# A change to a kernel

A Trainium2 kernel in raw Bass. Each change is traced through the code before it is run; then its result is given, and at the end why.

## The inputs

From the reference program:

~~~python
D_MODEL = 1024
BATCH = 1
SEQ = 512
DEPTH = 2
GRID_W = 64
CTX_LEN = 256
HEAD_DIM = 64
ROPE_THETA = 10000.0
EPS = 1e-6
Q_BLOCK = 128
NEG = -1e30
A_HEADS = 4
A_DQK = 64
A_DV = 2 * A_DQK
B_HEADS = 8
B_KV_HEADS = 2
B_DH = 64
WINDOW = 128
C_HEADS = 8
C_Q_RANK = 256
C_KV_RANK = 128
C_NOPE = 64
C_ROPE = 32
C_DV = 64
D_HEADS = 4
D_DK = 64
D_DV = 128
D_GATE_RANK = 16
D_GATE_TAU = 16.0
D_CHUNK = 64
P_HEADS = 8
P_NKEYS = 128
P_EXPERTS = P_NKEYS * P_NKEYS
P_DKEY = 256
P_TOPK = 16
P_TOK_BLOCK = 128
EVEN_SIZES = (A_HEADS * 2 * A_DQK, A_HEADS * 2 * A_DQK, A_HEADS * A_DV,
              B_HEADS * B_DH, B_KV_HEADS * B_DH, B_KV_HEADS * B_DH)
ODD_SIZES = (C_Q_RANK, C_KV_RANK, C_ROPE,
             D_HEADS * D_DK, D_HEADS * D_DK, D_HEADS * D_DV, D_GATE_RANK, D_GATE_RANK, D_HEADS * D_DV)
EVEN_IN = sum(EVEN_SIZES)
ODD_IN = sum(ODD_SIZES)
kernel_name = "hybrid_diffusion_diffattn_swa_mla_gla_peer"
F32 = jnp.float32
~~~

The reference program's inputs, by name, type and shape:

~~~text
x: float32 [1, 512, 1024]
c: float32 [1, 1024]
ctx: float32 [1, 256, 1024]
c_ctx: float32 [1024]
w_mod: float32 [2, 1024, 6144]
b_mod: float32 [2, 6144]
norm1: float32 [2, 1024]
norm2: float32 [2, 1024]
e_w_in: float32 [1, 1024, 2304]
e_w_out: float32 [1, 1024, 1024]
a_qn: float32 [1, 64]
a_kn: float32 [1, 64]
a_lq1: float32 [1, 64]
a_lk1: float32 [1, 64]
a_lq2: float32 [1, 64]
a_lk2: float32 [1, 64]
a_gn: float32 [1, 128]
b_qn: float32 [1, 64]
b_kn: float32 [1, 64]
b_sink: float32 [1, 8]
o_w_in: float32 [1, 1024, 1984]
o_w_out: float32 [1, 1024, 1024]
c_gq: float32 [1, 256]
c_gkv: float32 [1, 128]
c_wq_up: float32 [1, 256, 768]
c_wkv_up: float32 [1, 128, 1024]
c_qn: float32 [1, 96]
c_kn: float32 [1, 96]
d_wg_f: float32 [1, 16, 256]
d_bg_f: float32 [1, 256]
d_wg_b: float32 [1, 16, 256]
d_bg_b: float32 [1, 256]
d_gn: float32 [1, 128]
p_wq: float32 [2, 1024, 2048]
p_keys: float32 [2, 8, 2, 128, 128]
p_u: float32 [2, 16384, 1024]
p_v: float32 [2, 16384, 1024]
~~~

## The kernel

This version passes the check below. Parts that the changes do not touch are left out, as marked.

~~~python
from contextlib import ExitStack, contextmanager
import numpy as np
import concourse.bass as bass
from concourse import mybir
P = 128
D = 1024
KC = D // P
CTX, SEQ = 256, 512
CT, XT = CTX // P, SEQ // P
NT = CT + XT
TOK = NT * P
BANK = 512
# ... lines 13 to 22 left out
C_HEADS, C_NOPE, C_ROPE, C_DV = 8, 64, 32, 64
# ... lines 24 to 48 left out
class Stage:
# ... lines 50 to 58 left out
    def sb(self, name, shape, dt=F32):
        return self.ctx.enter_context(self.nc.sbuf_tensor(f"{self.name}_{name}", shape, dt))
# ... lines 61 to 63 left out
    def pool_dma_sems(self, m, name, n):
        return [m.ctx.enter_context(self.nc.semaphore(f"{self.name}_{name}{i}")) for i in range(n)]
# ... lines 66 to 70 left out
    def put(self, slot, item):
        self.items.setdefault(slot, []).append(item)
# ... lines 73 to 128 left out
def start(nc, m, a):
    with Stage(nc, "mod") as s:
# ... lines 131 to 137 left out
        with nc.Block() as block:
# ... lines 139 to 144 left out
            def _(act):
# ... lines 146 to 154 left out
                act.dma_start(m.ident[:, :], a["ident"]).then_inc(streams_loaded, 16)
# ... lines 156 to 203 left out
def modulated_norm(nc, m, name, vec, tiles, h_of, prefetch=None, keep=None):
    with Stage(nc, name) as s:
# ... lines 206 to 208 left out
        turned, copied, scaled, kept = s.sem("turned"), s.sem("copied"), s.sem("scaled"), s.sem("kept")
        with nc.Block() as block:
# ... lines 211 to 248 left out
            def _(pe):
                for n, t in enumerate(tiles):
# ... lines 251 to 253 left out
                    for k in range(KC):
                        tr = pe.transpose(m.ps[:, 2 * (n % 2) + k // 4, (k % 4) * P:(k % 4 + 1) * P],
                                          h_of(t)[:, k * P:(k + 1) * P], m.ident[:, :])
                    tr.then_inc(turned, 1)
# ... lines 258 to 349 left out
class InWeights:
# ... lines 351 to 355 left out
    def load(self, sp, n):
        for half in range(2):
            c = 2 * self.ORDER[n] + half
            if c < EVEN_IN // 256:
                sp.dma_start(self.w[:, n % 2, half].rearrange("p k n -> p (k n)"), self.src[c]).then_inc(self.loaded[n % 2], 16)
# ... lines 361 to 387 left out
        scaled, near_ready, rotated, copied = s.sem("scaled"), s.sem("near_ready"), s.sem("rotated"), s.sem("copied")
# ... lines 389 to 509 left out
class Turns:
    def __init__(self, m, s, bank):
        self.m, self.bank = m, bank
# ... lines 513 to 516 left out
        self.turned, self.copied = s.sem("part_turned"), s.sems("part_copied", 2)
        self.rest_turned, self.rest_copied = s.sem("rest_turned"), s.sem("rest_copied")
        self.at = {"turn": Table(), "copy": Table()}
        for n in range(len(self.rest)):
            self.at["turn"].put(3 + 6 * n, n)
            self.at["copy"].put(5 + 6 * n, n)
    def turn(self, pe, part, bank):
        x, blocks = part
        for j in range(blocks):
            tr = pe.transpose(self.m.ps[:, bank, j * P:(j + 1) * P], x[:, j * P:(j + 1) * P], self.m.ident[:, :])
        return tr
    def begin_tensor(self, pe):
        for n, part in enumerate(self.first):
            self.turn(pe, part, n).then_inc(self.turned, 1)
# ... lines 531 to 537 left out
    def tensor(self, pe, slot):
        for n in self.at["turn"](slot):
            if n:
                pe.wait_ge(self.rest_copied, n)
            self.turn(pe, self.rest[n], self.bank).then_inc(self.rest_turned, 1)
# ... lines 543 to 547 left out
class HeadUnits:
    def __init__(self, m, s, units, begin, probs, probsT, width, s_bank, s_banks, t_bank, o_bank):
        self.m, self.units, self.probs, self.probsT = m, units, probs, probsT
# ... lines 551 to 553 left out
        self.turned, self.copied, self.valued, self.taken = (s.sem(x) for x in ("turned", "copied", "valued", "taken"))
        self.width, self.split, self.splits = width, s.sem("split"), 0
        self.S = m.ps[:, s_bank:s_bank + s_banks, :].rearrange("p b n -> p (b n)").rearrange("p (c n) -> p c n", c=2)
        self.T, self.O = m.ps[:, t_bank, :], m.ps[:, o_bank, 0:P]
        names = ("score", "find", "exp", "mix", "turn", "copy", "value", "take")
# ... lines 559 to 561 left out
        for n, (t, i) in enumerate(units):
            b, a_head = begin[n], i < A_HEADS
            parts = [(0 if a_head else c, j) for c in range(1 if a_head else 2) for j in range(len(self.blocks(n)))]
            assert n == 0 or b + 4 > last_turn
            self.at["score"].put(b, n)
            self.at["find"].put(b + 3, n)
            self.at["exp"].put(b + 4, n)
# ... lines 569 to 574 left out
            for first in range(0, len(parts), 4):
                r = len(self.rounds)
                self.rounds.append((n, parts[first:first + 4]))
                for name, d in (("turn", 0), ("copy", 2), ("value", 2)):
# ... lines 579 to 581 left out
            self.at["take"].put(at + 2, n)
# ... lines 583 to 602 left out
        both = banks[0] & banks[1]
# ... lines 604 to 606 left out
    def tensor(self, pe, slot):
        m, KV = self.m, self.m.KV
        for r in self.at["value"](slot):
# ... lines 610 to 612 left out
            if n and r == self.first_round[n]:
                pe.wait_ge(self.taken, n)
            for x, (c, j) in enumerate(parts):
                vals = slice(VA + i * P, VA + (i + 1) * P) if i < A_HEADS else slice(VB + c * B_DH, VB + (c + 1) * B_DH)
                cols = slice(0, A_DV) if i < A_HEADS else slice(c * B_DH, (c + 1) * B_DH)
                mm = pe.matmul(self.O[:, cols], self.probsT[:, r % 2, x * P:(x + 1) * P], KV[:, self.blocks(n)[j], vals],
                               start=(j == 0), stop=(j == last), skip_group_check=True)
            mm.then_inc(self.valued, 1)
        for r in self.at["turn"](slot):
# ... lines 622 to 628 left out
            for x, (c, j) in enumerate(parts):
                tr = pe.transpose(self.T[:, x * P:(x + 1) * P], self.probs[:, c, j * P:(j + 1) * P], m.ident[:, :])
            tr.then_inc(self.turned, 1)
        for n in self.at["score"](slot):
# ... lines 633 to 646 left out
    def vector(self, dve, slot):
        m = self.m
        for n in self.at["take"](slot):
# ... lines 650 to 664 left out
            o.then_inc(self.taken, 1)
        for n in self.at["mix"](slot):
            w = len(self.blocks(n)) * P
            p0, p1 = self.probs[:, 0, 0:w], self.probs[:, 1, 0:w]
# ... lines 669 to 676 left out
        for n in self.at["find"](slot):
# ... lines 678 to 695 left out
    def scalar(self, act, slot):
        m = self.m
        for r in self.at["copy"](slot):
# ... lines 699 to 702 left out
            act.copy(self.probsT[:, r % 2, 0:wide], self.T[:, 0:wide]).then_inc(self.copied, 1)
        for n in self.at["exp"](slot):
# ... lines 705 to 709 left out
            if n >= 2:
                act.wait_ge(self.taken, n - 1)
            for c in range(2):
                e = act.activation(self.probs[:, c, 0:w], self.S[:, c, 0:w], ACT.Exp, bias=self.bias[:, n % 2, c:c + 1],
# ... lines 714 to 719 left out
def context_attention(nc, m, a):
    with Stage(nc, "ca") as s, Stage(nc, "ca0") as s0, Stage(nc, "ca1") as s1:
        mods, turns = Modulation(m, a, s, 1, [0, 1, 2], 8, (0,)), Turns(m, s, 1)
        heads = []
        for t, st in enumerate((s0, s1)):
            heads.append(HeadUnits(m, st, [(t, i) for i in range(2 * A_HEADS)], [12 * n + 6 * t for n in range(2 * A_HEADS)],
                                   st.sb("probs", [P, 2, CT * P]), st.sb("probsT", [P, 2, BANK]), CT * P, 2 + t, 1, 4 + 2 * t, 5 + 2 * t))
# ... lines 727 to 764 left out
def latents(nc, m, a, soft, silu):
    QW, KVW, GW, HN = C_HEADS * C_DQ, C_HEADS * (C_NOPE + C_DV), 2 * G_HEADS * G_DK, C_HEADS
    with Stage(nc, "lt") as s:
# ... lines 768 to 794 left out
        with nc.Block() as block:
            @block.sync
            def _(sp):
                half = GW // 2
# ... lines 799 to 804 left out
                sp.dma_start(gate_bias[:, 0:half], rows(a["d_bg_f"])).then_inc(loaded, 16)
                sp.dma_start(gate_bias[:, half:GW], rows(a["d_bg_b"])).then_inc(loaded, 16)
                sp.wait_ge(cleared, 1)
                sp.dma_start(wg[0:G_RANK, 0:half], a["d_wg_f"][0]).then_inc(loaded, 16)
                sp.dma_start(wg[G_RANK:2 * G_RANK, half:GW], a["d_wg_b"][0]).then_inc(loaded, 16)
            @block.tensor
            def _(pe):
                def turn(t):
# ... lines 813 to 816 left out
                    for n, (c, w) in enumerate(cols):
                        tr = pe.transpose(m.ps[0:w, 0, n * P:(n + 1) * P], m.Z[:, t, c:c + w], m.ident[:, :])
                    tr.then_inc(turned, 1)
# ... lines 820 to 838 left out
                turn(0)
                pe.wait_ge(loaded, 96)
                for t in range(NT):
                    if t + 1 < NT:
                        turn(t + 1)
                    up(t)
            @block.scalar
            def _(act):
# ... lines 847 to 856 left out
                def square(t):
# ... lines 858 to 861 left out
                    act.copy(m.V[:, t, :].rearrange("p (h d) -> p h d", h=HN),
                             kv_heads(t)[:, :, C_NOPE:C_NOPE + C_DV])
# ... lines 864 to 980 left out
class SoonUnits:
    PITCH = 14
    def __init__(self, m, s, first, s_bank, t_bank, o_bank):
        self.m = m
        self.probs = s.sb("probs", [P, 2, NT * P])
        self.top, self.bias, self.den, self.rec = (s.sb(x, [P, 2]) for x in ("top", "bias", "den", "rec"))
        (self.turned, self.copied, self.scored, self.biased, self.exped, self.normed, self.valued, self.taken) = (
            s.sem(x) for x in ("turned", "copied", "scored", "biased", "exped", "normed", "valued", "taken"))
        self.kq = [m.H[0:C_DQ, 2 + r, 0:BANK] for r in range(2)]
        self.probsT = [m.H[:, r, 0:BANK] for r in range(2)]
        self.oT = m.hT[:, 0:4, :]
        self.S = m.ps[:, s_bank:s_bank + 2, :].rearrange("p b n -> p (b n)")[:, 0:NT * P]
        self.T, self.o_bank = m.ps[:, t_bank, :], o_bank
        self.at = {name: Table() for name in ("prepare", "k_copy", "score", "find", "exp", "norm", "turn", "copy", "value", "take")}
        put = lambda name, slot, item: self.at[name].put(slot, item)
        for h in range(C_HEADS):
            b = first + self.PITCH * h
            ready = 0 if h == 0 else b - self.PITCH + 7
            for r in range(2):
                put("prepare", ready + r, (h, r))
                put("k_copy", ready + r + 1, (h, r))
            for x in range(2):
                for name, d in (("score", 0), ("find", 1), ("exp", 3), ("norm", 4)):
                    put(name, b + 4 * x + d, 2 * h + x)
            for i, d in enumerate((5, 9, 11)):
                put("turn", b + d, (h, i))
                put("copy", b + d + 1, (h, i))
                put("value", b + d + 2, (h, i))
            put("take", b + 14, h)
# ... lines 1010 to 1016 left out
    def half(self, h):
        return slice((h % 2) * C_DV, (h % 2 + 1) * C_DV)
    def tensor(self, pe, slot):
        m, K = self.m, C_DQ
        for u in self.at["score"](slot):
# ... lines 1022 to 1029 left out
        for h, r in self.at["prepare"](slot):
# ... lines 1031 to 1033 left out
            for n in range(4):
                tr = pe.transpose(self.T[0:K, n * P:(n + 1) * P], src[4 * r + n], m.ident[:, :])
            tr.then_inc(self.turned, 1)
        for h, i in self.at["turn"](slot):
            pe.wait_ge(self.normed, 2 * h + (1 if i == 0 else 2))
            pe.wait_ge(self.copied, self.turned_at(h, i))
            for n, (x, j) in enumerate(self.blocks(i)):
                tr = pe.transpose(self.T[:, n * P:(n + 1) * P], self.probs[:, x, j * P:(j + 1) * P], m.ident[:, :])
            tr.then_inc(self.turned, 1)
        for h, i in self.at["value"](slot):
            pe.wait_ge(self.copied, self.turned_at(h, i) + 1)
            if h and i == 0:
                pe.wait_ge(self.taken, h)
            for n, (x, j) in enumerate(self.blocks(i)):
                mm = pe.matmul(m.ps[self.half(h), self.o_bank, x * P:(x + 1) * P], m.V[:, j, h * C_DV:(h + 1) * C_DV],
                               self.probsT[(3 * h + i) % 2][:, n * P:(n + 1) * P],
                               start=(j == 0), stop=(j == NT - 1), skip_group_check=True)
            mm.then_inc(self.valued, 1)
    def vector(self, dve, slot):
        m = self.m
        for u in self.at["find"](slot):
# ... lines 1055 to 1059 left out
        for u in self.at["norm"](slot):
# ... lines 1061 to 1064 left out
            dve.tensor_scalar(self.probs[:, u % 2, :], self.probs[:, u % 2, :], self.rec[:, c], None, ALU.mult).then_inc(self.normed, 1)
        for h in self.at["take"](slot):
            dve.wait_ge(self.valued, 3 * h + 3)
            dve.tensor_copy(self.oT[self.half(h), h // 2, :], m.ps[self.half(h), self.o_bank, 0:2 * P]).then_inc(self.taken, 1)
    def scalar(self, act, slot):
        for u in self.at["exp"](slot):
# ... lines 1071 to 1074 left out
            act.activation(self.probs[:, u % 2, :], self.S, ACT.Exp, bias=self.bias[:, c], scale=C_DQ ** -0.5,
                           accum_out=self.den[:, c]).then_inc(self.exped, 1)
        for h, r in self.at["k_copy"](slot):
# ... lines 1078 to 1080 left out
            act.copy(self.kq[r], self.T[0:C_DQ, :]).then_inc(self.copied, 1)
        for h, i in self.at["copy"](slot):
# ... lines 1083 to 1085 left out
            act.copy(self.probsT[(3 * h + i) % 2], self.T).then_inc(self.copied, 1)
class LinearUnits:
# ... lines 1088 to 1090 left out
    def __init__(self, m, a, s, bank, soft, silu):
# ... lines 1092 to 1100 left out
        self.bank = bank
# ... lines 1102 to 1106 left out
        self.at = {name: Table() for name in ("gate", "silu", "sums", "exps", "scale", "turn", "copy", "kv", "update", "product",
                                              "mask", "output", "out_take", "root", "finish")}
        put = lambda name, slot, item: self.at[name].put(slot, item)
        put("gate", self.GATE, 0)
        b = self.SUMS
        for t in range(NT):
# ... lines 1113 to 1115 left out
            if t >= CT:
                put("turn", b + 8, t - CT)
# ... lines 1118 to 1145 left out
    def tensor(self, pe, slot):
        m, KW = self.m, self.KW
        A, B, C, _ = self.banks()
# ... lines 1149 to 1163 left out
        for x in self.at["turn"](slot):
            pe.wait_ge(self.scaled, CT + x + 1)
            for n in range(4):
                d, c = n // 2, n % 2 * P
                pe.transpose(A[:, n * P:(n + 1) * P], self.up[:, d, c:c + P], m.ident[:, :])
                tr = pe.transpose(B[:, n * P:(n + 1) * P], self.down[:, d, c:c + P], m.ident[:, :])
            tr.then_inc(self.turned, 1)
# ... lines 1171 to 1215 left out
    def vector(self, dve, slot):
# ... lines 1217 to 1263 left out
        for _ in self.at["finish"](slot):
# ... lines 1265 to 1267 left out
            for x in range(XT):
                for h in range(G_HEADS):
                    c = slice(C_HEADS * C_DV + h * G_DV, C_HEADS * C_DV + (h + 1) * G_DV)
                    dve.scalar_tensor_tensor(out=m.H[:, x, c], in0=m.H[:, x, c], scalar=self.ss[:, x, h:h + 1],
                                             in1=m.Z[:, CT + x, DR + h * G_DV:DR + (h + 1) * G_DV], op0=ALU.mult, op1=ALU.mult)
    def scalar(self, act, slot):
        m = self.m
        A, B, C, _ = self.banks()
        both = lambda x: x.rearrange("p (d n) -> p d n", d=2)
# ... lines 1277 to 1293 left out
        for x in self.at["out_take"](slot):
# ... lines 1295 to 1299 left out
            act.copy(m.H[:, x, C_HEADS * C_DV:D].rearrange("p (a b v) -> p b a v", b=2, v=G_DV),
# ... lines 1301 to 1347 left out
def expert_numbers(dve, m, layer, t, best, pos, at_, iota, hot, posf, part, partf, num, shift, total, shifted, chosen, exped):
# ... lines 1349 to 1359 left out
    for half in range(2):
        dve.tensor_tensor(hot, iota.unsqueeze(1).broadcast_to([P, SLOTS, TOPK]),
                          partf[:, half, :].unsqueeze(2).broadcast_to([P, SLOTS, TOPK]), ALU.is_equal)
        dve.drain()
        dve.tensor_tensor(h4, h4, halves[:, :, half, :].unsqueeze(2).broadcast_to([P, PH, TOPK, TOPK]), ALU.mult)
        dve.drain()
        dve.tensor_reduce(num[:, half, :], hot, AX.X, ALU.add)
# ... lines 1367 to 1383 left out
def first_choice(nc, m, a, layer, tiles, stream, w_out, first, src_of, h_of, grouped=False):
# ... lines 1385 to 1390 left out
    with Stage(nc, f"fc{layer}") as s:
# ... lines 1392 to 1409 left out
        q_done, qT_ready, scored, taken, claimed = (s.sem(x) for x in ("q_done", "qT_ready", "scored", "taken", "claimed"))
# ... lines 1411 to 1416 left out
        with nc.Block() as block:
# ... lines 1418 to 1442 left out
            def _(pe):
                def turn(n):
                    if grouped:
                        pe.wait_ge(o_ready, n + 1)
                    for k in range(first, KC):
                        tr = pe.transpose(m.ps[:, 2 * n + k // 4, (k % 4) * P:(k % 4 + 1) * P],
                                          src_of(tiles[n])[:, k * P:(k + 1) * P], m.ident[:, :])
                    tr.then_inc(o_turned, 1)
# ... lines 1451 to 1463 left out
                def hturn(n):
                    pe.wait_ge(h_ready, n + 1)
                    for k in range(KC):
                        tr = pe.transpose(m.ps[:, 2 * n + k // 4, (k % 4) * P:(k % 4 + 1) * P],
                                          h_of(tiles[n])[:, k * P:(k + 1) * P], m.ident[:, :])
                    tr.then_inc(h_turned, 1)
# ... lines 1470 to 1479 left out
                def score(u):
# ... lines 1481 to 1483 left out
                    else:
                        pe.wait_ge(taken, u - 1)
                    pe.matmul(m.ps[:, 6 + u % 2, 0:P], qT[:, u % 2, :], w_q[u % RING][:, KC * P:(KC + 1) * P],
                              start=True, stop=True).then_inc(scored, 1)
                for n in range(2):
                    turn(n)
# ... lines 1490 to 1492 left out
                for u in range(NU):
                    query(u)
                    if u:
                        score(u - 1)
                    if u == HTURN:
                        hturn(1)
                score(NU - 1)
            @block.scalar
            def _(act):
# ... lines 1502 to 1515 left out
                def score(u):
                    act.wait_ge(scored, u + 1)
                    dst = sc if u < NH else later
                    act.copy(dst[:, u % NH, :], m.ps[:, 6 + u % 2, 0:P]).then_inc(taken, 1)
# ... lines 1520 to 1530 left out
                for u in range(NU):
                    query(u)
                    if u:
                        score(u - 1)
# ... lines 1535 to 1539 left out
                score(NU - 1)
            @block.vector
            def _(dve):
# ... lines 1543 to 1548 left out
                def norm(n):
# ... lines 1550 to 1577 left out
                norm(0)
                gated(1, 0, BANK, 3)
                gated(1, BANK, D, 4)
                norm(1)
                for h in range(0, NH, 4):
                    dve.wait_ge(taken, h + 4)
# ... lines 1584 to 1597 left out
class LateScores:
    NH = 2 * PH
    def __init__(self, m, a, s, layer, groups, outs, out_slots, begin, pace, turned_of, q_banks, score_banks, place=None):
# ... lines 1601 to 1614 left out
        self.at = {name: Table() for name in ("load", "query", "query_copy", "score", "score_copy", "store")}
        self.copied = {}
        self.buffer = []
        last_use = []
        for g in range(len(groups)):
            for c in range(outs):
                self.add_item(out_slots[g][c], last_use)
            for hh in range(NH):
                u, slot = g * NH + hh, begin[g] + int(pace[g] * hh)
# ... lines 1624 to 1630 left out
                self.at["score"].put(scored, u)
# ... lines 1632 to 1661 left out
    def begin(self, sp):
# ... lines 1663 to 1675 left out
    def tensor(self, pe, slot):
        m = self.m
        nq, ns = len(self.q_banks), len(self.score_banks)
        for u in self.at["score"](slot):
# ... lines 1680 to 1728 left out
class LatentMixer:
    LOAD = 5
    def __init__(self, m, a, s, place, groups, begin, post, pace):
# ... lines 1732 to 1745 left out
        self.heads = HeadUnits(m, s, units, begin, s.sb("probs", [P, 2, NT * P]), s.sb("probsT", [P, 2, BANK]), NT * P, 2, 3, 5, 6)
        put = lambda name, slot, item: self.at[name].put(slot, item)
# ... lines 1748 to 1785 left out
    def begin(self, sp):
        m = self.m
        sp.dma_start(self.shift[:, :], rows(m.mods[0, 0:1, 3 * D:4 * D])).then_inc(self.vec_loaded, 16)
        self.late.begin(sp)
# ... lines 1790 to 1802 left out
    def tensor(self, pe, slot):
        m = self.m
        for g, i, r in self.at["o_turn"](slot):
# ... lines 1806 to 1810 left out
            for k in range(4):
                c = (4 * r + k) * P
                tr = pe.transpose(m.ps[:, 7, k * P:(k + 1) * P], m.R[:, t, c:c + P], m.ident[:, :])
            tr.then_inc(self.o_turned, 1)
# ... lines 1815 to 1828 left out
        for g, i, r in self.at["h_turn"](slot):
# ... lines 1830 to 1833 left out
            for k in range(4):
                c = (4 * r + k) * P
                tr = pe.transpose(m.ps[:, 7, k * P:(k + 1) * P], self.h_of(t)[:, c:c + P], m.ident[:, :])
            tr.then_inc(self.h_turned, 1)
# ... lines 1838 to 1877 left out
    def scalar(self, act, slot):
        m = self.m
        junk = self.hT[:, :, :].rearrange("p k c -> p (k c)")
        for g, i in self.at["gn_root"](slot):
            act.wait_ge(self.heads.taken, 8 * self.first[g + 1])
# ... lines 1883 to 1902 left out
class NextFront:
    CHUNKS, COLS = 8, ODD_IN // 8
    NORM_AT, FIRST, UNIT = (440, 453, 474, 520), 548, 6.5
    VEC_AT = (434, 465)
    def __init__(self, m, a, mixer, added, tiles, s):
# ... lines 1908 to 1913 left out
        probs = mixer.heads.probs[:, :, :].rearrange("p c n -> p (c n)")
        probsT = mixer.heads.probsT[:, :, :].rearrange("p c n -> p (c n)")
        self.h = probs[:, 0:D]
        self.staged = [x[:, 0:n * cols].rearrange("p (x c) -> p x c", c=cols) for x in (probs, probsT)]
# ... lines 1918 to 1924 left out
        self.at = {name: Table() for name in ("vec", "square", "scale", "norm", "shift", "turn", "turned", "load", "unit",
                                              "take", "store")}
        for v, slot in enumerate(self.VEC_AT):
            self.at["vec"].put(slot, v)
        for x, slot in enumerate(self.NORM_AT):
            if x % 2 == 0:
                self.at["scale"].put(slot, x // 2)
            for d, name in ((0, "square"), (3, "norm"), (4, "shift"), (5, "turn"), (7, "turned")):
                self.at[name].put(slot + d, x)
        for c in range(self.CHUNKS):
            for x in range(n):
                j = c * n + x
                slot = self.FIRST + int(self.UNIT * j)
                for part in range(2):
                    self.at["unit"].put(slot + part, (c, x, part))
                self.at["take"].put(slot + 3, (c, x))
# ... lines 1941 to 1948 left out
    def sync(self, sp, slot):
        m = self.m
        for v in self.at["vec"](slot):
            st = 1 - v
            if v == 0:
                sp.wait_ge(self.mixer.heads.taken, len(self.mixer.heads.units))
# ... lines 1955 to 1973 left out
    def tensor(self, pe, slot):
        m, n = self.m, len(self.tiles)
        for x in self.at["turn"](slot):
            pe.wait_ge(self.h_ready, x + 1)
            if x:
                pe.wait_ge(self.h_copied, x)
            for k in range(KC):
                tr = pe.transpose(m.ps[:, 2 + k // 4, k % 4 * P:(k % 4 + 1) * P], self.h[:, k * P:(k + 1) * P], m.ident[:, :])
            tr.then_inc(self.h_turned, 1)
        for c, x, part in self.at["unit"](slot):
            u = c * n + x
            if part == 0:
                pe.wait_ge(self.loaded[c % 2], 16 * (c // 2 + 1))
                pe.wait_ge(self.h_copied, n)
                if u >= 2:
                    pe.wait_ge(self.copied, u - 1)
            for k in range(4 * part, 4 * part + 4):
                mm = pe.matmul(m.ps[:, 4 + u % 2, 0:self.COLS], self.hT[:, x, k, :], self.w[c % 2][:, k * self.COLS:(k + 1) * self.COLS],
                               start=(k == 0), stop=(k == KC - 1))
            if part:
                mm.then_inc(self.done, 1)
                if x == n - 1:
                    pe.drain()
                    pe.sem_inc(self.used, 1)
    def vector(self, dve, slot):
        m = self.m
        for v in self.at["scale"](slot):
            dve.wait_ge(self.vec_loaded, (48, 80)[v])
            dve.scalar_tensor_tensor(out=self.scale, in0=self.scale, scalar=1.0, in1=self.gain, op0=ALU.add, op1=ALU.mult)
            dve.drain()
        for x in self.at["norm"](slot):
            dve.wait_ge(self.sq_done, x + 1)
            dve.reciprocal(self.rms[:, :], self.rms[:, :])
            dve.drain()
            dve.scalar_tensor_tensor(out=self.h, in0=m.R[:, self.tiles[x], :], scalar=self.rms[:, :], in1=self.scale,
                                     op0=ALU.mult, op1=ALU.mult)
        for x in self.at["shift"](slot):
            dve.drain()
            dve.tensor_tensor(self.h, self.h, self.shift, ALU.add).then_inc(self.h_ready, 1)
    def scalar(self, act, slot):
        m, n = self.m, len(self.tiles)
        for x in self.at["square"](slot):
            act.wait_ge(self.added, self.tiles[x] + 1)
            act.wait_ge(self.mixer.heads.taken, len(self.mixer.heads.units))
            if x:
                act.wait_ge(self.h_turned, x)
            act.activation(self.h, m.R[:, self.tiles[x], :], ACT.Square, accum_out=self.rms[:, :])
            act.drain()
            act.activation(self.rms[:, :], self.rms[:, :], ACT.Sqrt, bias=m.eps[:, :], scale=1.0 / D).then_inc(self.sq_done, 1)
        for x in self.at["turned"](slot):
            act.wait_ge(self.h_turned, x + 1)
            act.copy(self.hT[:, x, :, :], m.ps[:, 2:4, :].rearrange("p b (k c) -> p (b k) c", c=P)).then_inc(self.h_copied, 1)
        for c, x in self.at["take"](slot):
            u = c * n + x
            act.wait_ge(self.done, u + 1)
            if c == 0 and x == 0:
                act.wait_ge(self.h_turned, n)
            if c >= 2 and x == 0:
                act.wait_ge(self.stored[c % 2], 16 * (c // 2))
            act.copy(self.staged[c % 2][:, x, :], m.ps[:, 4 + u % 2, 0:self.COLS]).then_inc(self.copied, 1)
class BesideFirst:
    def __init__(self, m, a, s, added, place):
        n = 2 * A_HEADS
        begin = [9 * k for k in range(n)] + [73 + 10 * k for k in range(3 * n)]
        self.mixer = LatentMixer(m, a, s, place, [[0], [1], [2, 3]], begin, [79, 202, 337], [4.4, 4.4, 4.4])
        self.front = NextFront(m, a, self.mixer, added, [0, 1, 2, 3], s)
        self.late = self.mixer.late
    def begin(self, sp):
        self.mixer.begin(sp)
    def sync(self, sp, slot):
        self.mixer.sync(sp, slot)
        self.front.sync(sp, slot)
    def end(self, sp):
        self.front.end(sp)
    def tensor(self, pe, slot):
        self.mixer.tensor(pe, slot)
        self.front.tensor(pe, slot)
    def vector(self, dve, slot):
        self.mixer.vector(dve, slot)
        self.front.vector(dve, slot)
    def scalar(self, act, slot):
# ... lines 2055 to 2061 stand in the diff
        self.top, self.bias, self.den, self.rec, self.rms = (s.sb(x, [P, 2]) for x in ("top", "bias", "den", "rec", "rms"))
        (self.k_turned, self.k_copied, self.scored, self.biased, self.exped, self.normed, self.turned, self.copied, self.valued,
         self.taken) = (s.sem(x) for x in ("k_turned", "k_copied", "scored", "biased", "exped", "normed", "turned", "copied",
                                           "valued", "taken"))
        (self.shift_loaded, self.scales_loaded, self.o_turned, self.o_copied, self.out_taken, self.sq_done, self.h_ready,
         self.h_turned, self.h_copied) = (s.sem(x) for x in ("shift_loaded", "scales_loaded", "o_turned", "o_copied", "out_taken",
                                                             "sq_done", "h_ready", "h_turned", "h_copied"))
        spare = m.K[:, :, :].rearrange("p t d -> p (t d)")
        self.hT = spare[:, 0:2 * D].rearrange("p (k c) -> p k c", c=2 * P)
        self.junk, self.gate, self.scale = spare[:, 0:D], spare[:, 2 * D:3 * D], spare[:, 3 * D:4 * D]
        self.oT, self.shift = m.hT[:, 0:4, :], m.hT[:, 4:8, :].rearrange("p k c -> p (k c)")
        self.units = [(h, x) for h in range(C_HEADS) for x in range(2)]
        self.S = m.ps[:, 2:4, :].rearrange("p b n -> p (b n)")[:, 0:NT * P]
        self.T = m.ps[:, 4, :]
        names = ("prepare", "k_copy", "score", "find", "exp", "norm", "turn", "copy", "value", "take", "o_turn", "o_copy", "out",
                 "out_take", "square", "n2_scale", "n2_shift", "h_turn", "h_copy", "scales")
        self.at = {name: Table() for name in names}
        put = lambda name, slot, item: self.at[name].put(slot, item)
        begin = [self.FIRST + int(self.UNIT * u) for u in range(len(self.units))]
        for u, (h, x) in enumerate(self.units):
# ... lines 2082 to 2095 stand in the diff
            put("o_copy", p + 2 + x, x)
        out_slots = [p + 2 + 3 * k for k in range(KC)]
        for k in range(KC):
            put("out", out_slots[k], k)
        for x in range(2):
            for half in range(2):
                put("out_take", p + 26 + 2 * x + half, (x, half))
            put("square", p + 28 + 2 * x, x)
            put("n2_scale", p + 31 + 2 * x, x)
            put("n2_shift", p + 32 + 2 * x, x)
            for r in range(2):
                put("h_turn", p + 33 + 4 * x + 2 * r, (x, r))
                put("h_copy", p + 35 + 4 * x + 2 * r, (x, r))
        self.late_at = p + self.LATE
        self.late = LateScores(m, a, s, 1, [[CT + 2, CT + 3]], KC, [out_slots], [self.late_at], [4.0],
                               lambda tiles, k: self.hT[:, k, :], [4, 5], [6, 7])
    def blocks(self, r):
        return range(4 * (r % 2), min(4 * (r % 2) + 4, NT))
    def half(self, h):
        return slice((h % 2) * C_DV, (h % 2 + 1) * C_DV)
    def begin(self, sp):
        m = self.m
        sp.dma_start(self.shift, rows(m.mods[1, 0:1, 3 * D:4 * D])).then_inc(self.shift_loaded, 16)
        self.late.begin(sp)
    def sync(self, sp, slot):
        m = self.m
        for _ in self.at["scales"](slot):
            sp.wait_ge(self.k_copied, 2 * C_HEADS)
            sp.dma_start(self.gate, rows(m.mods[1, 0:1, 2 * D:3 * D])).then_inc(self.scales_loaded, 16)
            sp.dma_start(self.scale, rows(m.n2_scale[1])).then_inc(self.scales_loaded, 16)
        self.late.sync(sp, slot)
    def end(self, sp):
        pass
    def tensor(self, pe, slot):
        m, K = self.m, C_DQ
        for r in self.at["value"](slot):
# ... lines 2132 to 2141 stand in the diff
            u = r // 2
            pe.wait_ge(self.normed, u + 1)
            if r:
                pe.wait_ge(self.copied, r)
            for n, j in enumerate(self.blocks(r)):
                tr = pe.transpose(self.T[:, n * P:(n + 1) * P], self.probs[:, u % 2, j * P:(j + 1) * P], m.ident[:, :])
            tr.then_inc(self.turned, 1)
        for u in self.at["score"](slot):
            h, x = self.units[u]
            pe.wait_ge(self.k_copied, 2 * h + 2)
            if u:
                pe.wait_ge(self.exped, u)
            for c, w in ((0, BANK), (BANK, NT * P - BANK)):
                mm = pe.matmul(self.S[:, c:c + w], self.kq[:, (NT + x) * P:(NT + x + 1) * P], self.kq[:, c:c + w], start=True, stop=True)
            mm.then_inc(self.scored, 1)
        for h, r in self.at["prepare"](slot):
            if h or r:
                pe.wait_ge(self.k_copied, 2 * h + r)
            src = [m.K[:, t, h * K:(h + 1) * K] for t in range(NT)] + [m.Qb[:, x, h * K:(h + 1) * K] for x in range(2)]
            for n in range(4):
                tr = pe.transpose(m.ps[0:K, 6, n * P:(n + 1) * P], src[4 * r + n], m.ident[:, :])
            tr.then_inc(self.k_turned, 1)
        for x in self.at["o_turn"](slot):
            if x == 0:
                pe.wait_ge(self.k_copied, 2 * C_HEADS)
            for k in range(4):
                c = C_HEADS * C_DV + k * P
                tr = pe.transpose(m.ps[:, 6 + x, k * P:(k + 1) * P], m.H[:, 2 + x, c:c + P], m.ident[:, :])
            tr.then_inc(self.o_turned, 1)
        for k in self.at["out"](slot):
            self.late.wait_loaded(pe, k)
            if k == 0:
                pe.wait_ge(self.taken, len(self.units))
            if k == 4:
                pe.wait_ge(self.o_copied, 2)
            src = self.oT if k < 4 else self.hT
            for x in range(2):
                for c in range(2):
                    mm = pe.matmul(m.ps[:, 2 + 2 * x + c, :], src[:, k, x * P:(x + 1) * P],
                                   self.late.bufs[self.late.buffer[k]][:, c * BANK:(c + 1) * BANK], start=(k == 0), stop=(k == KC - 1))
            mm.then_inc(self.late.used, 1)
        for x, r in self.at["h_turn"](slot):
            pe.wait_ge(self.h_ready, x + 1)
            if x:
                pe.wait_ge(self.h_copied, r + 1)
            for k in range(4):
                c = (4 * r + k) * P
                tr = pe.transpose(m.ps[:, 6 + r, k * P:(k + 1) * P], m.H[:, 2 + x, c:c + P], m.ident[:, :])
            tr.then_inc(self.h_turned, 1)
        if slot == self.late_at:
            pe.wait_ge(self.h_copied, 4)
        self.late.tensor(pe, slot)
    def vector(self, dve, slot):
        m = self.m
# ... lines 2196 to 2202 stand in the diff
            dve.reciprocal(self.rec[:, c], self.den[:, c])
            dve.drain()
            dve.tensor_scalar(self.probs[:, u % 2, :], self.probs[:, u % 2, :], self.rec[:, c], None, ALU.mult).then_inc(self.normed, 1)
        for u in self.at["find"](slot):
            c = slice(u % 2, u % 2 + 1)
            dve.wait_ge(self.scored, u + 1)
            dve.tensor_reduce(self.top[:, c], self.S, AX.X, ALU.max)
            dve.drain()
            dve.tensor_scalar(self.bias[:, c], self.top[:, c], -C_DQ ** -0.5, None, ALU.mult).then_inc(self.biased, 1)
        for x, half in self.at["out_take"](slot):
            cols, bank = slice(half * BANK, (half + 1) * BANK), m.ps[:, 2 + 2 * x + half, :]
            dve.wait_ge(self.late.used, KC)
            dve.wait_ge(self.scales_loaded, 32)
            dve.tensor_tensor(bank, bank, self.gate[:, cols], ALU.mult)
            dve.drain()
            dve.tensor_tensor(m.R[:, CT + 2 + x, cols], m.R[:, CT + 2 + x, cols], bank, ALU.add).then_inc(self.out_taken, 1)
        for x in self.at["n2_scale"](slot):
            dve.wait_ge(self.sq_done, x + 1)
            dve.reciprocal(self.rms[:, x:x + 1], self.rms[:, x:x + 1])
            dve.drain()
            dve.scalar_tensor_tensor(out=m.H[:, 2 + x, :], in0=m.R[:, CT + 2 + x, :], scalar=self.rms[:, x:x + 1], in1=self.scale,
                                     op0=ALU.mult, op1=ALU.mult)
        for x in self.at["n2_shift"](slot):
            dve.wait_ge(self.shift_loaded, 16)
            dve.drain()
            dve.tensor_tensor(m.H[:, 2 + x, :], m.H[:, 2 + x, :], self.shift, ALU.add).then_inc(self.h_ready, 1)
    def scalar(self, act, slot):
        m = self.m
        for h, r in self.at["k_copy"](slot):
            act.wait_ge(self.k_turned, 2 * h + r + 1)
            if h and r == 0:
                act.wait_ge(self.scored, 2 * h)
            act.copy(self.kq[:, r * BANK:(r + 1) * BANK], m.ps[0:C_DQ, 6, :]).then_inc(self.k_copied, 1)
        for r in self.at["copy"](slot):
            w = len(self.blocks(r)) * P
            act.wait_ge(self.turned, r + 1)
            if r >= 2:
                act.wait_ge(self.valued, r - 1)
            act.copy(self.probsT[:, r % 2, 0:w], self.T[:, 0:w]).then_inc(self.copied, 1)
        for u in self.at["exp"](slot):
            c = slice(u % 2, u % 2 + 1)
            act.wait_ge(self.biased, u + 1)
            if u >= 2:
                act.wait_ge(self.turned, 2 * u - 2)
            act.activation(self.probs[:, u % 2, :], self.S, ACT.Exp, bias=self.bias[:, c], scale=C_DQ ** -0.5,
                           accum_out=self.den[:, c]).then_inc(self.exped, 1)
        for x in self.at["o_copy"](slot):
            act.wait_ge(self.o_turned, x + 1)
            act.copy(self.hT[:, 4:8, x * P:(x + 1) * P], m.ps[:, 6 + x, :].rearrange("p (k c) -> p k c", c=P)).then_inc(self.o_copied, 1)
        for x in self.at["square"](slot):
            act.wait_ge(self.out_taken, 2 * x + 2)
            act.activation(self.junk, m.R[:, CT + 2 + x, :], ACT.Square, accum_out=self.rms[:, x:x + 1])
            act.drain()
            act.activation(self.rms[:, x:x + 1], self.rms[:, x:x + 1], ACT.Sqrt, bias=m.eps[:, :], scale=1.0 / D).then_inc(self.sq_done, 1)
        for x, r in self.at["h_copy"](slot):
            act.wait_ge(self.h_turned, 2 * x + r + 1)
            act.copy(self.hT[:, 4 * r:4 * r + 4, x * P:(x + 1) * P], m.ps[:, 6 + r, :].rearrange("p (k c) -> p k c", c=P))\
                .then_inc(self.h_copied, 1)
        self.late.scalar(act, slot)
class ChoicePlan:
    def __init__(self, T, ready):
        self.sc_load, self.steps, self.exp = Table(), {}, {}
        for t in range(1, T):
            base, quarters = (t - 1) * SLOTS, 4
            free = base + 2
            for q in range(quarters):
                load = max(base + 2, ready(t, q) + 2)
                self.sc_load.put(load, (t, q))
                first = max(free, load + 6)
                for k in range(4):
                    self.steps[first + 2 * k] = 1
                free = first + 8
            rest = 18
            for k in range(rest):
                slot = free + k * (base + SLOTS - 9 - free) // rest
                self.steps[slot] = self.steps.get(slot, 0) + 1
                if k == 9:
                    self.exp[slot + 1] = t
                    shifted = slot
            assert slot > shifted + 1 and slot < base + SLOTS - 2
def run_experts(nc, m, a, layer, tiles, last, make_beside, h_of, mixes, take_at):
    T, t0 = len(tiles), tiles[0]
    NH = 2 * PH
    RING = m.ring.shape[1]
    NQ = NH // 4
    with Stage(nc, f"ex{layer}") as s, Stage(nc, f"bs{layer}") as side:
        ring, landed = m.ring, m.landed
        expert, gates = m.expert, m.gates
        dots = s.sb("dots", [P, 2, SLOTS])
        act_w, weight = s.sb("act_w", [P, 4]), s.sb("weight", [P, 4])
        diag = s.sb("diag", [P, 4, P])
        g = s.sb("g", [P, D])
        dotted, diag_ready, spent = s.sem("dotted"), s.sem("diag_ready"), s.sem("spent")
        claimed, g_loaded = s.sem("claimed"), s.sem("g_loaded")
        summed, mix_taken, added, stored = s.sem("summed"), s.sem("mix_taken"), s.sem("added"), s.sem("stored")
        scores = [m.later_scores(layer)] if layer else [s.sb("sc", [P, NH, NK])[:, :, :], m.later_scores(layer)]
        rest = s.sb("rest", [P, 4, TOPK * TOPK])
        val, pos = m.val, m.pos
        best, at_ = m.best, m.at
        shift = s.sb("shift", [P, PH, TOPK])
        posf = rest[:, 0, :].rearrange("p (h k) -> p h k", k=TOPK)
        partf, num = (rest[:, n, :].rearrange("p (a k) -> p a k", a=2) for n in (1, 2))
        part = rest[:, 3, :].bitcast(U32).rearrange("p (a k) -> p a k", a=2)
        iota, total = m.iota, s.sb("total", [P, PH])
        sc_loaded, sc_read = s.sems("sc_loaded", NQ), s.sem("sc_read")
        shifted, exped, chosen, weighed = s.sem("shifted"), s.sem("exped"), s.sem("chosen"), s.sem("weighed")
        def score_of(t):
            return scores[t % len(scores)]
        beside = make_beside(side, added, (score_of, len(scores), sc_read, t0))
        late = beside.late
        def direct(t):
            return t == 1 or late.place is not None and late.covers(t0 + t)
        def ready(t, q):
            return late.copied[late.last_head(t0 + t, q)] if late.covers(t0 + t) else 0
        plan = ChoicePlan(T, ready)
        loads = [sum(not direct(u) for u in range(1, t + 1)) for t in range(T)]
        head_rest = rest[:, :, 0:NK]
        def flat_scores(t):
            return score_of(t).rearrange("p h k -> p (h k)")
        def mix_banks(t):
            return m.ps[:, 2 * (t % mixes):2 * (t % mixes) + 2, :]
        with nc.Block() as block:
            @block.sync
            def _(sp):
# ... lines 2327 to 2337 left out
                beside.begin(sp)
                load_g(1 if t0 < CT else 0)
                for slot in range(T * SLOTS):
# ... lines 2341 to 2352 left out
                if last:
                    store_out(T - 1)
                    sp.wait_ge(stored, 16 * T)
            @block.gpsimd
            def _(pool):
                for slot in range(EARLY, T * SLOTS):
# ... lines 2359 to 2366 left out
            def _(dve):
                def choose(t):
# ... lines 2369 to 2399 left out
                    for half in range(2):
                        dve.tensor_tensor(hot, iota[:, :].unsqueeze(1).broadcast_to([P, SLOTS, TOPK]),
                                          partf[:, half, :].unsqueeze(2).broadcast_to([P, SLOTS, TOPK]), ALU.is_equal)
                        dve.drain()
                        yield
                        dve.tensor_tensor(h4, h4, halves[:, :, half, :].unsqueeze(2).broadcast_to([P, PH, TOPK, TOPK]), ALU.mult)
                        dve.drain()
                        yield
                        dve.tensor_reduce(num[:, half, :], hot, AX.X, ALU.add)
# ... lines 2409 to 2428 left out
                def take(t):
# ... lines 2430 to 2438 left out
                for slot in range(T * SLOTS):
                    t, n, r = slot // SLOTS, slot % SLOTS, slot % RING
                    if n == 0 and t + 1 < T:
                        steps = choose(t + 1)
                    if t and n == take_at:
                        take(t - 1)
# ... lines 2445 to 2451 left out
                take(T - 1)
            @block.scalar
            def _(act):
# ... lines 2455 to 2457 left out
                for slot in range(T * SLOTS):
# ... lines 2459 to 2462 left out
                    if slot in plan.exp:
                        shift_exp(plan.exp[slot])
# ... lines 2465 to 2471 left out
                    act.activation(diag[:, b, :], m.ident[:, :], ACT.Copy, scale=weight[:, b:b + 1]).then_inc(diag_ready, 1)
            @block.tensor
            def _(pe):
                for slot in range(T * SLOTS):
# ... lines 2476 to 2480 left out
                    for half in range(2):
                        mm = pe.matmul(mix_banks(t)[:, half, :], diag[:, b, :],
                                       ring[:, r, D + half * BANK:D + (half + 1) * BANK],
# ... lines 2484 to 2488 left out
def shape_constants():
# ... lines 2490 to 2505 left out
    return {"tri": tri, "iota": np.arange(TOPK, dtype=np.float32)[None, :], "ident": np.eye(P, dtype=np.float32), "band": band} | rope(B_DH, "rope_ab") | rope(C_ROPE, "rope_c")
def program(nc, a, out):
    with ExitStack() as ctx:
# ... lines 2509 to 2514 left out
        m.R = ctx.enter_context(nc.sbuf_tensor("R", [P, NT, D], F32))
        m.ident = ctx.enter_context(nc.sbuf_tensor("ident_sb", [P, P], F32))
        m.eps = ctx.enter_context(nc.sbuf_tensor("eps", [P, 1], F32))
        m.csil = ctx.enter_context(nc.sbuf_tensor("csil", [P, KC, 6], F32))
        m.ps = ctx.enter_context(nc.psum_tensor("ps", [P, 8, BANK], F32))
# ... lines 2520 to 2539 left out
        with (nc.sbuf_tensor("KV", [P, NT, KV_W], F32) as m.KV, nc.sbuf_tensor("H0", [P, 3, D], F32) as m.H,
              nc.sbuf_tensor("Qc", [P, CT, D], F32) as m.Qc):
            with nc.sbuf_tensor("hT0", [P, KC, TOK], F32) as m.hT:
                with nc.sbuf_tensor("Hn", [P, NT, D], F32) as Hn, Stage(nc, "win0") as s:
# ... lines 2544 to 2552 left out
            with nc.sbuf_tensor("hTc", [P, KC, CT * P], F32) as m.hT, nc.sbuf_tensor("ring0", [P, 8, 2 * D], F32) as m.ring:
# ... lines 2554 to 2557 left out
        with (nc.sbuf_tensor("H", [P, XT, D], F32) as m.H, nc.sbuf_tensor("V", [P, NT, C_HEADS * C_DV], F32) as m.V,
              nc.sbuf_tensor("K", [P, NT, C_HEADS * C_DQ], F32) as m.K, nc.sbuf_tensor("Qb", [P, 2, C_HEADS * C_DQ], F32) as m.Qb):
            h_of = lambda t: m.H[:, t - CT, :]
            with nc.sbuf_tensor("hT1", [P, KC, 2 * P], F32) as m.hT:
                with nc.sbuf_tensor("Z1", [P, NT, ODD_IN], F32) as m.Z:
# ... lines 2563 to 2575 left out
                    with (nc.sbuf_tensor("LG", [P, NT, 2 * G_HEADS * G_DK], F32) as m.LG,
                          nc.sbuf_tensor("Qa", [P, SOON, C_HEADS * C_DQ], F32) as m.Qa):
                        with nc.sbuf_tensor("state", [P, 2, 10, 2 * G_DV], F32) as m.state:
# ... lines 2579 to 2585 left out
                with nc.sbuf_tensor("ring1", [P, 8, 2 * D], F32) as m.ring:
                    m.landed = [ctx.enter_context(nc.semaphore(f"landed1_{r}")) for r in range(8)]
                    first_choice(nc, m, a, 1, SOON_TILES, 0, a["o_w_out"][0], C_HEADS * C_DV // P, h_of, h_of)
                    run_experts(nc, m, a, 1, XTILES, True, lambda s, added, place: LatentPair(m, a, s), h_of, 1, 2)
def kernel(**inputs):
# ... lines 2591 to 2601 left out
    pair = np.arange(B_HEADS).reshape(2, B_HEADS // 2).T.reshape(-1)
# ... lines 2603 to 2619 left out
~~~

## The check

Each version is built for the chip and then run in the instruction-level simulator with its race detector on. The run must end, and the outputs must be finite and agree with the reference within bounds. A version can fail by a data race, a semaphore race, a deadlock, NaN or inf, wrong values, a read of memory that it has not written, or a refusal by the build. The simulator fills memory that was never written with NaN and refuses most reads of bytes that still belong to an earlier tile.

## Change 1, to the kernel above

~~~diff
--- before.py
+++ after.py
@@ -2055,7 +2055,7 @@
         self.mixer.scalar(act, slot)
         self.front.scalar(act, slot)
 class LatentPair:
-    FIRST, UNIT, LATE = 4, 5.5, 44
+    FIRST, UNIT, LATE = 4, 5.5, 42
     def __init__(self, m, a, s):
         self.m, self.a = m, a
         self.kq, self.probs, self.probsT = s.sb("kq", [C_DQ, (NT + 2) * P]), s.sb("probs", [P, 2, NT * P]), s.sb("probsT", [P, 2, BANK])
@@ -2082,14 +2082,14 @@
             b = begin[u]
             if x == 0:
                 for r in range(2):
-                    put("prepare", b - 4 + 2 * r, (h, r))
-                    put("k_copy", b - 3 + 2 * r, (h, r))
-            for name, d in (("score", 0), ("find", 3), ("exp", 4), ("norm", 6), ("take", 14)):
+                    put("prepare", max(b - 6 + 3 * r, r), (h, r))
+                    put("k_copy", max(b - 3 + 2 * r, 1 + 2 * r), (h, r))
+            for name, d in (("score", 0), ("find", 3), ("exp", 4), ("norm", 6), ("take", 17)):
                 put(name, b + d, u)
             for r in range(2):
                 for name, d in (("turn", 7), ("copy", 9), ("value", 9)):
                     put(name, b + d + 3 * r, 2 * u + r)
-        p = begin[-1] + 15
+        p = begin[-1] + 18
         put("scales", p, 0)
         for x in range(2):
             put("o_turn", p + x, x)
@@ -2132,10 +2132,10 @@
             u = r // 2
             h = self.units[u][0]
             pe.wait_ge(self.copied, r + 1)
-            if u and r % 2 == 0:
-                pe.wait_ge(self.taken, u)
+            if u >= 2 and r % 2 == 0:
+                pe.wait_ge(self.taken, u - 1)
             for n, j in enumerate(self.blocks(r)):
-                mm = pe.matmul(m.ps[self.half(h), 5, 0:P], m.V[:, j, h * C_DV:(h + 1) * C_DV], self.probsT[:, r % 2, n * P:(n + 1) * P],
+                mm = pe.matmul(m.ps[self.half(h), 5 + 2 * (u % 2), 0:P], m.V[:, j, h * C_DV:(h + 1) * C_DV], self.probsT[:, r % 2, n * P:(n + 1) * P],
                                start=(j == 0), stop=(j == NT - 1), skip_group_check=True)
             mm.then_inc(self.valued, 1)
         for r in self.at["turn"](slot):
@@ -2196,7 +2196,8 @@
         for u in self.at["take"](slot):
             h, x = self.units[u]
             dve.wait_ge(self.valued, 2 * u + 2)
-            dve.tensor_copy(self.oT[self.half(h), h // 2, x * P:(x + 1) * P], m.ps[self.half(h), 5, 0:P]).then_inc(self.taken, 1)
+            dve.tensor_copy(self.oT[self.half(h), h // 2, x * P:(x + 1) * P], m.ps[self.half(h), 5 + 2 * (u % 2), 0:P])\
+                .then_inc(self.taken, 1)
         for u in self.at["norm"](slot):
             c = slice(u % 2, u % 2 + 1)
             dve.wait_ge(self.exped, u + 1)
~~~

### Trace

1. The diff, hunk by hunk.
 - `LATE` goes from 44 to 42.
 - `prepare` moves to `max(b - 6 + 3 * r, r)` and `k_copy` to `max(b - 3 + 2 * r, 1 + 2 * r)` (PSUM bank 6, `kq`, `k_turned`, `k_copied`).
 - `take` moves from b+14 to b+17 and `p` from `begin[-1] + 15` to `+ 18`, which moves scales, o_turn, out, square, h_turn and late.
 - The value matmul writes bank `5 + 2 * (u % 2)`, and its wait becomes `taken >= u - 1` for u >= 2.
 - The take reads the same alternating bank.

2. Slots. `begin[u] = 4 + int(5.5 * u)` gives 4, 9, 15, 20, 26, ..., 81, 86. Head h starts at 4 + 11h. For h=0, prepare is at 0 and 1, and k_copy is at 1 and 3. For h=1 (b=15), prepare is at 9 and 12, k_copy at 12 and 14. For h=7 (b=81), prepare is at 75 and 78, k_copy at 78 and 80. No slot is negative.

3. Can prepare and k_copy block each other? Prepare (0,1) at PE slot 1 waits for `k_copied >= 1`, from ACT slot 1, which waits for `k_turned >= 1`, from PE slot 0. Prepare (1,0) at slot 9 waits for 2, from ACT slot 3. k_copy (1,0) at slot 12 waits for `k_turned >= 3` (PE slot 9) and `scored >= 2` (score of unit 1, also slot 9). Prepare (1,1) at PE slot 12 waits for `k_copied >= 3`, from ACT slot 12, where `k_copy` comes first in `scalar`. ACT slot 12 asks nothing of PE slot 12 in the printed part. Score of unit 2 at slot 15 waits for `k_copied >= 4`, from ACT slot 14. The chain only points backwards.

4. Does the earlier prepare overwrite bank 6 before it is copied? The wait `pe.wait_ge(self.k_copied, 2 * h + r)` precedes every transpose after the first and counts exactly the earlier copies. Is `kq` overwritten while a score reads it? `act.wait_ge(self.scored, 2 * h)` holds r=0, and r=1 follows it on the same engine. Both close. The K and Qb sources are overwritten only by scales, `hT` and `junk`. Scales waits for `k_copied >= 16`, and `o_turn` waits for the same count before the o_copy into `hT`.

5. Value and take by hand. Unit 0 writes bank 5 in rounds 0 and 1 at slots 13 and 16; take 0 is at 21. Unit 1 writes bank 7 at 18 and 21; take 1 is at 26. Unit 2 (bank 5, partitions 64 to 127) has its first value at 24 and waits for `taken >= 1`, from slot 21. Unit 3 (bank 7) is at 29 and waits for 2, from slot 26. Unit 15 writes bank 7 at 95 and 98, waiting for `taken >= 14`, which is take 13, slot 75+17=92. The count u-1 covers unit u-2, the last user of the same bank. While DVE reads bank 5, PE can write bank 7 only. No collision and no cycle here.

6. Accumulation. The Trainium skill's PSUM page says that a first matmul clears the bits over the bank and the quadrants written. A unit has j=0 with `start` and j=5 with `stop`, both rounds in the same bank since u = r // 2 in value. With `u % 2 == x`, bank 5 is x=0 and bank 7 is x=1. The next group in that bank starts only after the former has been taken. Take picks the same bank expression and waits for `valued >= 2 * u + 2`. Both outputs are fp32 and VectorE may read PSUM, so the operands are legal.

7. `probsT[:, r % 2]` and T keep their waits: turn waits for `copied >= r`, copy for `valued >= r - 1`. The new value wait is looser, but a copy cannot run ahead of the value two rounds before. The `probs` waits are untouched as well.

8. Bank 7 now has a user before `o_turn`. p = 86 + 18 = 104. `o_turn` x=0 at 104 writes bank 6, x=1 at 105 writes bank 7. Take 15, which reads bank 7, is at 103. The only explicit wait in `o_turn` is `k_copied >= 16`, reached at ACT slot 80. The wait for `taken >= 16` stands in `out` at slot 106, too late for slot 105. Can the transpose at 105 meet the take at 103?

9. The surrounding loop has to be looked at for another order. DVE, ACT and PE each run `for slot in range(T * SLOTS)`. PE's mix matmul in a slot reads `diag[:, b, :]`, which ACT writes from `weight` with `.then_inc(diag_ready, 1)`, and that weight comes from `dots`. The exact waits are in left-out lines. The printed buffers still show the data chain: the dot of slot 104 feeds the diag of slot 104, which feeds the PE matmul of slot 104. With a chain without lag, PE slot 105 lies behind PE matmul 104, behind ACT diag 104, behind DVE dot 104, which is issued after take 15 in DVE iteration 103. The PSUM page calls the VectorE queue strict FIFO, and the VectorE page says that a next op starts only once the pipe is empty, with the exception of ops that are not held. Take 15 has only reads of bank 7 to finish, a [64,128] copy, well before a later full-width dot ends. The transposes on PE are in program order behind matmul 104. The access is thus ordered through the experts, though by no semaphore of `LatentPair`; this rests on the left-out waits being per slot.

10. Other reuse after p. `out` at 106 writes banks 2 to 5. `taken >= 16` implies `valued` 32, hence `copied` 32 (bank 4 read done), and all exps on banks 2 and 3 done. Bank 5 was last taken by unit 14. Closed by `if k == 0: pe.wait_ge(self.taken, len(self.units))`. The last read of oT data follows the same wait.

11. `h_turn` in banks 6 and 7 starts at p+33 = 137 and waits for `h_ready`. That follows `sq_done`, `out_taken` and `late.used`, and so the k=4 wait for `o_copied >= 2`. The o_copy reads of banks 6 and 7 are done.

12. Late. late_at = 104 + 42 = 146; it was 101 + 44 = 145. The last h_copy is p+35+4+2 = 145, and `pe.wait_ge(self.h_copied, 4)` stands at 146 before the queries. This protects `hT` and score banks 6 and 7. The gap between the last out (127) and the first query shrinks from 21 to 19 slots; the ring placement is in left-out lines, but pace and out spacing are unchanged.

13. `ChoicePlan` for t=2 (base 128): the last query is 146 + 60 = 206. The copied slot is not printed, but moves by one slot. If it is near 212, load is 214, first 220, free 228, and the 18 steps span 228 to 245, under `base + SLOTS - 2` = 254, with the exp slot near 238. A shift of one leaves the assertion room.

14. Expert work in the shifted area: `out_take` at 130 to 133 touches R of CT+2 and CT+3 and banks 2 to 5. DVE's own take at slot 130 touches banks 0 and 1 and the first tile. H of those tiles is not needed by experts until slot 256. No overlap.

15. Weighing. Deadlock, wrong counts and wrong banks are closed by steps 3 to 7 and 10. The riskiest new access is the transpose of `o_turn` x=1 into bank 7 at slot 105 after take 15 at slot 103. What closes it is the per-slot mix matmul reading `diag[:, b, :]` behind `diag_ready`, one slot after that take. The remaining doubt is a race there, should the hidden waits lag. The forecast is that the version passes.

Verdict before the run: it passes the check (chance of passing: 77 in 100).

### Result

The version passed the check. It also gave the right result on a Trainium2 chip.

## Why change 1 passed

A near version failed with a data race:

~~~text
PsumBankConflict: PSUM bank conflict (core 0): DVE READ(ps) and the earlier PE WRITE(ps) both use PSUM bank 5, partitions 0-31, and nothing orders them: the earlier instruction is PE instruction #5380 and engine DVE is only synchronized with PE instructions through #5372.
Prior Instruction I-33175 :  PE Matmult out=[dt.float32@ps_set+2688:[[4096, 64], [1, 128]]] in=[dt.float32@bs1_probsT_set+384:[[1024, 128], [1, 128]], dt.float32@V_set+1536:[[3072, 128], [1, 64]]] start_tensor_calc=False stop_tensor_calc=False tile_size=(128, 64) tile_position=(0, 0)  update:S[bs1_valued]++1
[cut]
~~~

From that version to this one (the hunks that bear on the fault; 4 others are left out):

~~~diff
--- before.py
+++ after.py
@@ -2136,5 +2136,5 @@
                 pe.wait_ge(self.taken, u - 1)
             for n, j in enumerate(self.blocks(r)):
-                mm = pe.matmul(m.ps[self.half(h), 5, u % 2 * P:(u % 2 + 1) * P], m.V[:, j, h * C_DV:(h + 1) * C_DV], self.probsT[:, r % 2, n * P:(n + 1) * P],
+                mm = pe.matmul(m.ps[self.half(h), 5 + 2 * (u % 2), 0:P], m.V[:, j, h * C_DV:(h + 1) * C_DV], self.probsT[:, r % 2, n * P:(n + 1) * P],
                                start=(j == 0), stop=(j == NT - 1), skip_group_check=True)
             mm.then_inc(self.valued, 1)
@@ -2197,5 +2197,6 @@
             h, x = self.units[u]
             dve.wait_ge(self.valued, 2 * u + 2)
-            dve.tensor_copy(self.oT[self.half(h), h // 2, x * P:(x + 1) * P], m.ps[self.half(h), 5, u % 2 * P:(u % 2 + 1) * P]).then_inc(self.taken, 1)
+            dve.tensor_copy(self.oT[self.half(h), h // 2, x * P:(x + 1) * P], m.ps[self.half(h), 5 + 2 * (u % 2), 0:P])\
+                .then_inc(self.taken, 1)
         for u in self.at["norm"](slot):
             c = slice(u % 2, u % 2 + 1)
~~~

The place most easily broken is the value accumulator. The wait before a unit's first round is now `pe.wait_ge(self.taken, u - 1)`. PE may therefore write unit u while DVE still reads unit u - 1. What keeps this legal is the bank `5 + 2 * (u % 2)`, written in the matmul and read by the same expression in the take. Neighbouring units use banks 5 and 7, and the wait covers unit u - 2, the last user of the same bank.

The near version had the same wait but kept bank 5 for every unit and split only its columns: `u % 2 * P:(u % 2 + 1) * P`. Its message names a PE matmult at `ps_set+2688`. That is 5 * 512 + 128, so bank 5, columns from 128. `V_set+1536` gives block 3 and head 0, and `probsT_set+384` gives the fourth piece. This is the last matmul of unit 1's first round. The DVE read is likely the take of unit 0.

The deciding rule stands in the message and the Trainium skill's PSUM page: conflicts go by bank and quadrant, so disjoint columns do not help. Bank 7 was free because no other printed access of `LatentPair` uses it before `o_turn`: scores use banks 2 and 3, `self.T` bank 4 and the prepares bank 6. `o_turn` meets bank 7 only at slot 105, after take 15 at slot 103. No printed wait of `LatentPair` orders that pair.

The trace in hindsight. The forecast was right. Step 5 decided it: unit 2 in bank 5 waits for `taken >= 1`, unit 3 in bank 7 for 2, unit 15 for 14.

Step 3, "The chain only points backwards", is false: prepare (0,1) at PE slot 1 waits for ACT slot 1, and prepare (1,1) at PE slot 12 waits for ACT slot 12. Both are same-slot waits.

Step 5, "PE can write bank 7 only", is false: scores write banks 2 and 3, turns bank 4, prepares bank 6. Only the value matmuls are so limited.

Step 9 rested on left-out waits and on a guess about when a dot ends. The pass settles, for the simulator, that bank 7 is ordered there, not by which wait. Step 13's copied slot 212 is also a guess; the build settles that the assertion held.

To carry over. When a wait on a PSUM accumulator is loosened by one unit so that PE runs beside the VectorE read, check that neighbouring units lie in different banks (disjoint columns of one bank on the same partitions still conflict) and who uses the second bank next.
